# A change to a kernel

A Trainium2 kernel in Tile. Each change is traced through the code before it is run; then its result is given, and at the end why.

## The inputs

From the reference program:

~~~python
D_MODEL = 2048
BATCH = 1
SEQ = 256
DEPTH = 1
MLA_HEADS = 8
MLA_NOPE = 128
MLA_ROPE = 64
MLA_QK = MLA_NOPE + MLA_ROPE
MLA_V = 128
Q_LORA = 512
KV_LORA = 256
ROPE_THETA = 10000.0
Q_BLOCK = 128
ML_HEADS = 8
ML_DQK = 128
ML_DV = 128
ML_CONV = 4
ML_CHUNK = 64
F_BIAS_LO = 3.0
F_BIAS_HI = 6.0
MLA_W = MLA_HEADS * MLA_V
ML_W = ML_HEADS * ML_DV
N_GROUPS = 4
EXP_PER_GROUP = 8
N_EXPERTS = N_GROUPS * EXP_PER_GROUP
TOP_K = 2
D_FF_EXPERT = 512
EPS = 1e-6
IN_SIZES = (Q_LORA, KV_LORA, MLA_ROPE, 2 * ML_HEADS * ML_DQK, ML_HEADS * ML_DV, ML_W, ML_HEADS, ML_HEADS, D_MODEL, D_MODEL)
IN_COLS = Q_LORA + KV_LORA + MLA_ROPE + 2 * ML_HEADS * ML_DQK + ML_HEADS * ML_DV + ML_W + 2 * ML_HEADS + 2 * D_MODEL
kernel_name = "hybrid_mla_mlstm_hmoe_adaln"
~~~

The reference program's inputs, by name, type and shape:

~~~text
x: float32 [1, 256, 2048]
c: float32 [1, 2048]
positions: int32 [1, 256]
w_ada: float32 [1, 2048, 12288]
b_ada: float32 [1, 12288]
norm_mix_g: float32 [1, 2048]
w_in: float32 [1, 2048, 9040]
q_a_norm_g: float32 [1, 512]
w_uq: float32 [1, 512, 1536]
kv_a_norm_g: float32 [1, 256]
w_ukv: float32 [1, 256, 2048]
q_norm_g: float32 [1, 192]
k_norm_g: float32 [1, 192]
conv_w: float32 [1, 4, 2048]
conv_b: float32 [1, 2048]
b_mlstm_gates: float32 [1, 2, 8]
mlstm_norm_g: float32 [1, 1024]
w_proj_a: float32 [1, 1024, 2048]
w_proj_b: float32 [1, 1024, 2048]
w_out: float32 [1, 2048, 2048]
norm_ffn_g: float32 [1, 2048]
w_group: float32 [1, 2048, 4]
b_group: float32 [1, 4]
w_router: float32 [1, 2048, 32]
b_router: float32 [1, 32]
w_gate_e: float32 [1, 32, 2048, 512]
w_up_e: float32 [1, 32, 2048, 512]
w_down_e: float32 [1, 32, 512, 2048]
~~~

## The kernel

This version passes the check below. Parts that the changes do not touch are left out, as marked.

~~~python
from contextlib import ExitStack
import numpy as np
import concourse.bass as bass
import concourse.tile as tile
from concourse import mybir
from concourse._compat import with_exitstack
F32 = mybir.dt.float32
F32R = mybir.dt.float32r
I32 = mybir.dt.int32
U32 = mybir.dt.uint32
AF = mybir.ActivationFunctionType
ALU = mybir.AluOpType
AX = mybir.AxisListType
PSUM = bass.MemoryType.PSUM
P = 128
T = 256
D = 2048
KT = D // P
H = 8
EPS = 1e-6
NE = 32
NEG = -1.0e30
HEAD_QK = 4
A2_BUFS = 38
TURN = [4, 9]
B2 = 12
AHEAD = 6
ADA_NUM, ADA_DEN = 3, 7
GATE_AHEAD = 4
HEAD_N = 7 + HEAD_QK
def _slots(*spec):
    out, n = {}, 0
    for name, w in spec:
        out[name] = slice(n, n + w)
        n += w
    return out, n
COLS, NCOLS = _slots(("b_ada", 96), ("mix_g", 16), ("qa_g", 4), ("kva_g", 2), ("qn_g", 1), ("qr_g", 1), ("kn_g", 1),
                     ("kr_g", 1), ("conv_w", 64), ("conv_b", 16), ("ml_g", 8), ("ffn_g", 16), ("gate_b", 16),
                     ("route_b", 36), ("inv", 1), ("cond", 16))
CONST, NCONST = _slots(("ident", 128), ("ones", 128), ("ustrict", 128), ("iota1", 128), ("giota", 32), ("eiota", 32),
                       ("ltmask", 32), ("static", 32), ("ecol", 1), ("scol", 1))
MASKS, NMASKS = _slots(("causal", 128), ("mask_st", 384), ("upper", 256), ("rot", 128), ("dup", 128), ("sel8", 64))
DENSE = 0
HEAVY = [("dense", 0), ("dense", 1), ("dense", 2), ("stack", 3, 1), ("stack", 4, 1), ("stack", 5, 1), ("stack", 6, 1)]
LIGHT = [("stack", 15, 4), ("stack", 19, 4), ("stack", 23, 4), ("stack", 27, 4), ("stack", 7, 2), ("stack", 9, 2),
         ("stack", 11, 2), ("stack", 13, 2)]
@with_exitstack
def decoder_layer_kernel(ctx, tc, xT, c, pos, cols_d, const_d, mask_d, w_ada, w_head, w_half, w_blk, w_mlv, w_pa, w_pb, w_out,
                         w_uq, w_ukv, w_rt, w_gu, w_dn, outT, probe=lambda *a: None):
    nc = tc.nc
    act, vec, pe, pool = nc.scalar, nc.vector, nc.tensor, nc.gpsimd
    ctx.enter_context(tc.manual_schedule(engines={mybir.EngineType.SP}))
    keep = ctx.enter_context(tc.tile_pool(name="keep", bufs=1))
    psum = ctx.enter_context(tc.tile_pool(name="psum", bufs=8, space=PSUM))
    big = ctx.enter_context(tc.tile_pool(name="big", bufs=9))
    w4 = ctx.enter_context(tc.tile_pool(name="w4", bufs=3))
    def bank(name):
        return psum.tile([P, 512], F32, name=name, tag="bank")
    def u8(name, dt=F32):
        return big.tile([P, 2048], dt, name=name, tag="u8")
    def flat(x):
        return x.rearrange("p a t -> p (a t)")
    def by2(x):
        return x.rearrange("p (a t) -> p a t", t=T)
    xs = keep.tile([P, KT, T], F32, name="xs")
    cols = keep.tile([P, NCOLS], F32, name="cols")
    const = keep.tile([P, NCONST], F32, name="const")
    mod = keep.tile([P, 96], F32, name="mod")
    gs = keep.tile([P, 2, KT], F32, name="gs")
    bada1 = keep.tile([P, 96], F32, name="bada1")
    epsc = keep.tile([P, 1], F32, name="epsc")
    rstd2 = keep.tile([P, T], F32, name="rstd2")
    rtok = keep.tile([P, 2], F32, name="rtok")
    lgc = keep.tile([P, 36], F32, name="lgc")
    lg = keep.tile([P, 2, 40], F32, name="lg")
    def col(name, i=0, n=1, p0=0, p1=P):
        s = COLS[name].start + i
        return cols[p0:p1, s:s + n]
    def con(name, a=0, b=None, p1=P):
        s = CONST[name]
        return const[:p1, s.start + a:(s.stop if b is None else s.start + b)]
    ident, ones = con("ident"), con("ones")
    cond = u8("cond")
    nc.sync.dma_start(cond, c.to_broadcast([P, D]))
    nc.scalar.dma_start(cols, cols_d)
    nc.scalar.dma_start(const, const_d)
    act.activation(cond, cond, AF.Silu)
    for i in range(2):
        nc.sync.dma_start(xs[:, 8 * i:8 * i + 8], xT[:, 8 * i:8 * i + 8])
    vec.memset(epsc, EPS)
    pool.memset(lg, NEG)
    vec.tensor_scalar(bada1, col("b_ada", 0, 96), 1.0, None, op0=ALU.add)
    def ada(i):
        raw = u8("raw")
        nc.sync.dma_start(raw, w_ada[i])
        vec.scalar_tensor_tensor(raw, raw, 1.0, cond, op0=ALU.mult, op1=ALU.mult, accum_out=mod[:, i:i + 1])
    def ada_bias(a, b):
        vec.tensor_tensor(mod[:, a:b], mod[:, a:b], col("b_ada", a, b - a), op=ALU.add)
    def ada_gain(which, k0, k1, base, g):
        s = slice(base + k0, base + k1)
        if k1 - k0 == 1:
            vec.tensor_scalar(gs[:, which, k0:k1], mod[:, s], bada1[:, s], col(g, k0), op0=ALU.add, op1=ALU.mult)
        else:
            vec.tensor_tensor(gs[:, which, k0:k1], mod[:, s], bada1[:, s], op=ALU.add)
            vec.tensor_tensor(gs[:, which, k0:k1], gs[:, which, k0:k1], col(g, k0, k1 - k0), op=ALU.mult)
    def rsqrt(out, ssum, n):
        act.activation(out, ssum, AF.Ln, bias=epsc, scale=1.0 / n)
        act.activation(out, out, AF.Exp, scale=-0.5)
    phase_a = ExitStack()
    a1 = phase_a.enter_context(tc.tile_pool(name="a1", bufs=1))
    a2 = phase_a.enter_context(tc.tile_pool(name="a2", bufs=A2_BUFS))
    masks = a1.tile([P, NMASKS], F32, name="masks")
    nc.scalar.dma_start(masks, mask_d)
    def msk(name, a=0, b=None, p1=P):
        s = MASKS[name]
        return masks[:p1, s.start + a:(s.stop if b is None else s.start + b)]
    def t2(name, dt=F32):
        return a2.tile([P, 512], dt, name=name, tag="t2")
    def pair(name, dt=F32):
        return by2(t2(name, dt))
    def split(raw):
        n = raw.shape[-1]
        hi = w4.tile([P, 1024], F32R, name="whi", tag="whi")[:, :n]
        lo = w4.tile([P, 1024], F32R, name="wlo", tag="wlo")[:, :n]
        act.activation(hi, raw, AF.Copy)
        vec.tensor_tensor(lo, raw, hi.bitcast(F32), op=ALU.subtract)
        return hi, lo
    def split_act(src, name):
        hi, lo = pair(name + "h", F32R), pair(name + "l", F32R)
        act.activation(hi, src, AF.Copy)
        vec.tensor_tensor(lo, src, hi.bitcast(F32), op=ALU.subtract)
        return hi, lo
    def mm3(out, wh, wl, xh, xl, first, last):
        pe.matmul(out, wh, xh, start=first, stop=False)
        pe.matmul(out, wh, xl, start=False, stop=False)
        pe.matmul(out, wl, xh, start=False, stop=last)
    ssum = bank("ssum")
    acc = t2("acc")
    for i in range(8):
        sq = t2("sq") if i else acc
        act.activation(by2(sq), xs[:, 2 * i:2 * i + 2], AF.Square)
        if i:
            pool.tensor_tensor(acc, acc, sq, op=ALU.add)
    for j in range(2):
        pe.matmul(ssum[:, :T], ones, acc[:, j * T:(j + 1) * T], start=j == 0, stop=j == 1)
    rstd = t2("rstd")
    rsqrt(rstd[:, :T], ssum[:, :T], D)
    hh = [u8("hh", F32R).rearrange("p (k t) -> p k t", t=T) for _ in range(2)]
    hl = [u8("hl", F32R).rearrange("p (k t) -> p k t", t=T) for _ in range(2)]
    def hhk(k):
        return hh[k // 8][:, k % 8]
    def hlk(k):
        return hl[k // 8][:, k % 8]
    rest_ada = list(range(32, 48)) + list(range(64, 80)) + list(range(48, 64)) + list(range(80, 96))
    ada_done = {47: lambda: ada_bias(32, 48), 79: lambda: ada_gain(1, 0, KT, 64, "ffn_g"),
                63: lambda: ada_bias(48, 64), 95: lambda: ada_bias(80, 96)}
    side, pend = [], []
    ticks, headless = [0], [False]
    def step():
        while side:
            try:
                next(side[0])
                return
            except StopIteration:
                side.pop(0)
    def tick():
        ticks[0] += 1
        step()
        if headless[0] and rest_ada and (ticks[0] * ADA_NUM) // ADA_DEN > ((ticks[0] - 1) * ADA_NUM) // ADA_DEN:
            i = rest_ada.pop(0)
            ada(i)
            ada_done.get(i, lambda: None)()
    def emit():
        w, fn, after = pend.pop(0)
        fn(*w)
        if after:
            after()
        tick()
    def push(raw, fn, after=None):
        pend.append((split(raw), fn, after))
        if len(pend) > 1:
            emit()
    def flush():
        while pend:
            emit()
    def load(src):
        raw = u8("raw")
        nc.sync.dma_start(raw, src)
        return raw
    def push_block(raw, out, kt, xh, xl, after=None):
        for h in range(kt // 8):
            def fn(wh, wl, h=h):
                for k in range(8):
                    n = h * 8 + k
                    s = slice(k * P, (k + 1) * P)
                    mm3(out, wh[:, s], wl[:, s], xh(n), xl(n), n == 0, n == kt - 1)
            push(raw[:, h * 1024:(h + 1) * 1024], fn, after if h == kt // 8 - 1 else None)
    def evac(src, name, gain=None):
        t = t2(name)
        if gain:
            act.activation(t, src, AF.Identity, scale=col(gain))
        else:
            act.activation(t, src, AF.Copy)
        return by2(t)
    def square(src):
        t = t2("sq")
        act.activation(t, src, AF.Square)
        return by2(t)
# ... lines 209 to 211 left out
    def half_pair(src, half, after):
        raw = load(src[half])
        b = bank("hp")
        for i in range(2):
            push_block(raw[:, i * 1024:(i + 1) * 1024], b[:, i * T:(i + 1) * T], 8, lambda k: hhk(k + 8 * half),
                       lambda k: hlk(k + 8 * half), (lambda: after(b)) if i else None)
# ... lines 218 to 222 left out
                def fn(wh, wl, n0=g * 4 + q * 2):
                    for j in range(2):
                        n = n0 + j
                        k = n + 8 * half
                        ns = slice(j * 512, j * 512 + 512)
                        for tt in range(2):
                            ts = slice(tt * P, (tt + 1) * P)
                            pe.matmul(vb[tt], hhk(k)[:, ts], wh[:, ns], start=n == 0, stop=False)
                            pe.matmul(vb[tt], hlk(k)[:, ts], wh[:, ns], start=False, stop=False)
                            pe.matmul(vb[tt], hhk(k)[:, ts], wl[:, ns], start=False, stop=n == 7)
                push(raw[:, q * 1024:(q + 1) * 1024], fn, (lambda: after(vb)) if g == 1 and q == 1 else None)
            yield
    def keep_part(*keys):
        def after(bs):
            for key, b in zip(keys, bs if isinstance(bs, list) else [bs]):
                part[key] = t2("part")
                act.activation(part[key], b, AF.Copy)
        return after
    def add_part(*keys, then=None):
        def after(bs):
            for key, b in zip(keys, bs if isinstance(bs, list) else [bs]):
                vec.tensor_tensor(part[key], b, part[key], op=ALU.add)
            if then:
                then()
        return after
    def first_halves():
        for i in range(6):
            half_pair(w_half[i], 0, keep_part(("qk", i)))
            yield
        for nh in range(2):
            yield from v_half(nh, 0, keep_part(("v", nh, 0), ("v", nh, 1)))
        for i in range(4):
            half_pair(w_half[6 + i], 0, keep_part(("o", i)))
            yield
    trig = t2("trig")
    cs, sn = trig[:, :T], trig[:, T:]
    def rope_tables():
        pi = a2.tile([P, T], I32, name="pi", tag="t2")
# ... lines 261 to 276 left out
    def conv(i, src):
        if qk[i // 2] is None:
            qk[i // 2] = pair("qk")
        t = qk[i // 2]
        y = t[:, i % 2]
        act.activation(y, src, AF.Identity, bias=col("conv_b", i), scale=col("conv_w", 48 + i))
        for s in (1, 2, 3):
            vec.scalar_tensor_tensor(y[:, s:], src[:, :T - s], col("conv_w", 16 * (3 - s) + i), y[:, s:],
                                     op0=ALU.mult, op1=ALU.add)
        if i % 2:
            act.activation(t, t, AF.Silu)
    def head_out():
        cq.extend(evac(hb[i], "cq") for i in range(2))
        ckv.append(evac(hb[2], "ckv"))
        nar.append(t2("nar"))
        act.activation(nar[0][:, :T], hblk[6], AF.Copy)
        sqc.extend(square(hb[i]) for i in range(3))
        yield
        for i in range(HEAD_QK):
            conv(i, hblk[7 + i])
            yield
        tc.keep_in_program_order(act.activation(trig, trig, AF.Sin))
    def after_head():
        headless[0] = True
        side.extend([head_out(), lora_norm(), k_rope()])
    rope_tables()
    def conv_pair(i):
        for j in range(2):
            conv(HEAD_QK + 2 * i + j, part["qk", i][:, j * T:(j + 1) * T])
            yield
# ... lines 307 to 326 left out
    def rope(src, n):
        w = n * T
        rp = bank("rp")
        pe.matmul(rp[:, :w], msk("rot"), flat(src)[:, :w], start=True, stop=True)
        a, b = pair("ra"), pair("rb")
        for dst, s0, tr in ((a, src, cs), (b, by2(rp), sn)):
            vec.tensor_tensor(dst[:, :n], s0[:, :n], tr[:, None, :].to_broadcast([P, n, T]), op=ALU.mult)
        vec.tensor_tensor(a[:, :n], a[:, :n], b[:, :n], op=ALU.add)
        return a
    stat = {}
    SC = 192.0 ** -0.5
    def sel(h):
        return con("ident", h, h + 1, p1=8).to_broadcast([8, P])
    def head_stat(which, pr, sq, extra):
        for h in range(2):
            p0 = 64 * h
# ... lines 343 to 352 left out
    def q_rope(i):
        yield
        qr[i] = rope(qr[i], 2)
        yield
# ... lines 357 to 361 left out
                def fn(wh, wl, b=b):
                    for j in range(2):
                        for k in range(4):
                            s = slice(j * 512 + k * P, j * 512 + (k + 1) * P)
                            xh, xl = cn[k // 2]
                            mm3(b[:, j * T:(j + 1) * T], wh[:, s], wl[:, s], xh[:, k % 2], xl[:, k % 2], k == 0, k == 3)
                def after(b=b, ch=ch, half=half):
                    s = square(b)
                    if ch == 2:
                        qr[half], sqr[half] = evac(b, "qr", "qr_g"), s
                        side.append(q_rope(half))
                    else:
                        pr = 2 * ch + half
                        qn[pr] = evac(b, "qn", "qn_g")
                        side.append(head_stat("q", pr, s, sqr[pr // 2][:, pr % 2]))
                push(raw[:, half * 1024:(half + 1) * 1024], fn, after)
    def k_rope():
        kb = bank("kb")
        pe.matmul(kb[:, :T], msk("dup", p1=64), nar[0][0:64, :T], start=True, stop=True)
        kd = t2("kd")
        vec.tensor_scalar(kd[:, :T], kb[:, :T], col("kr_g"), None, op0=ALU.mult)
        act.activation(kd[:, T:], kb[:, :T], AF.Square)
        kro.append(None)
        kro.append(kd[:, T:])
        yield
        kro[0] = rope(by2(kd), 1)[:, 0]
        yield
    rq = a1.tile([P, 2, 8], F32, name="rq")
    def qk_scale():
        rows = []
        for which in "qk":
            r = a2.tile([8, T], F32, name="rrow", tag="t2")
# ... lines 394 to 398 left out
        for tt in range(2):
# ... lines 400 to 417 left out
            def fn(wh, wl, bs=bs):
                for i in range(4):
                    for k in range(2):
                        s = slice(i * 256 + k * P, i * 256 + (k + 1) * P)
                        mm3(bs[i // 2][:, (i % 2) * T:(i % 2 + 1) * T], wh[:, s], wl[:, s], xh[:, k], xl[:, k], k == 0, k == 1)
            def after(bs=bs, half=half):
                for i in range(2):
                    s = square(bs[i])
                    kn[2 * half + i] = evac(bs[i], "kn", "kn_g")
                    side.append(head_stat("k", 2 * half + i, s, kro[1]))
# ... lines 428 to 431 left out
            def fn(wh, wl, vb=vb):
                for k in range(2):
                    ns = slice(k * 512, k * 512 + 512)
                    for tt in range(2):
                        ts = slice(tt * P, (tt + 1) * P)
                        pe.matmul(vb[tt], xh[:, k, ts], wh[:, ns], start=k == 0, stop=False)
                        pe.matmul(vb[tt], xl[:, k, ts], wh[:, ns], start=False, stop=False)
                        pe.matmul(vb[tt], xh[:, k, ts], wl[:, ns], start=False, stop=k == 1)
            def after(vb=vb):
                row = []
                for tt in range(2):
                    v = t2("vv")
                    act.activation(v, vb[tt], AF.Copy)
                    row.append(v)
                vv.append(row)
            push(raw[:, nh * 1024:(nh + 1) * 1024], fn, after)
    def vslice(v, st, h):
        return v[h // 4][st][:, (h % 4) * P:(h % 4 + 1) * P]
    oT = [None] * 4
    def score(out, h, ts, ns):
        pr = h // 2
        pe.matmul(out, qn[pr][:, h % 2, ts], kn[pr][:, h % 2, ns], start=True, stop=False)
        pe.matmul(out, qr[pr // 2][:, pr % 2, ts], kr[pr][:, h % 2, ns], start=False, stop=True)
    def softmax(s, h0, nh, w, tt):
        sv = s.rearrange("p (h w) -> p h w", w=w)
        mx = a1.tile([P, 8], F32, name="mx", bufs=4)
        vec.tensor_reduce(mx[:, :nh], sv, axis=AX.X, op=ALU.max)
        vec.scalar_tensor_tensor(mx[:, :nh], mx[:, :nh], -1.0, rq[:, tt, h0:h0 + nh], op0=ALU.mult, op1=ALU.mult)
        for h in range(nh):
            act.activation(sv[:, h], sv[:, h], AF.Exp, bias=mx[:, h:h + 1], scale=rq[:, tt, h0 + h:h0 + h + 1],
                           accum_out=mx[:, 4 + h:5 + h])
        vec.reciprocal(mx[:, 4:4 + nh], mx[:, 4:4 + nh])
        vec.tensor_tensor(sv, sv, mx[:, 4:4 + nh, None].to_broadcast([P, nh, w]), op=ALU.mult)
        return sv
# ... lines 466 to 508 left out
    def ml_v():
        for nh in range(2):
            def then(nh=nh):
                mlv[nh] = [part["v", nh, 0], part["v", nh, 1]]
            for _ in v_half(nh, 1, add_part(("v", nh, 0), ("v", nh, 1), then=then)):
                pass
    ml = {}
    def ml_gates():
        li = a1.tile([P, 2, 8], F32, name="li")
        lf = a1.tile([P, 6, 16], F32, name="lf")
        gb = bank("gb")
        for tt in range(2):
# ... lines 521 to 530 left out
        act.activation(e, e, AF.Exp, scale=-1.0)
        vec.tensor_scalar(u, e, 1.0, None, op0=ALU.add)
# ... lines 533 to 535 left out
        vec.tensor_tensor(d, d, u, op=ALU.mult)
        vec.tensor_tensor(l, l, d, op=ALU.subtract)
        vec.tensor_scalar(f, f, 0.0, None, op0=ALU.min)
        vec.tensor_tensor(nlf, l, f, op=ALU.subtract)
# ... lines 540 to 551 left out
        cb = bank("cb")
# ... lines 553 to 555 left out
        acol = a1.tile([P, 2, 8], F32, name="acol")
        vec.tensor_tensor(acol, cb[:, 0:16].rearrange("p (a h) -> p a h", h=8), li, op=ALU.add)
        sc = [a2.tile([8, 384], F32, name=f"sc{i}", tag="t2") for i in range(2)]
# ... lines 559 to 565 left out
        m = a2.tile([8, 384], F32, name="mrow", tag="t2")
        vec.tensor_copy(m[:, 0:T], sc[i][:, P:])
        vec.tensor_copy(m[:, T:], sc[i][:, T:384])
        em = a2.tile([8, T], F32, name="em", tag="t2")
# ... lines 570 to 578 left out
    def ml_heads():
# ... lines 580 to 606 left out
        dn = a2.tile([8, T], F32, name="dn", tag="t2")
# ... lines 608 to 631 left out
    def pick(lst, i):
        return lambda k: lst[k // 2][i][:, k % 2]
    def pair_gemm(srcs, name, after):
        b = bank(name)
        for i in range(2):
            push_block(load(srcs[i]), b[:, i * T:(i + 1) * T], KT, hhk, hlk, (lambda: after(b)) if i else None)
    def proj_gemm(src, x, after):
        raw = load(src)
        b = bank("pjb")
        for i in range(2):
            push_block(raw[:, i * 1024:(i + 1) * 1024], b[:, i * T:(i + 1) * T], 8, pick(x, 0), pick(x, 1),
                       (lambda: after(b)) if i else None)
    firsts, n_first = first_halves(), 0
    for k in range(KT):
        ada(16 + k)
        ada(k)
# ... lines 648 to 651 left out
        hp = t2("hp")
        vec.scalar_tensor_tensor(hp[:, :T], xs[:, k], gs[:, 0, k:k + 1], rstd[:, :T], op0=ALU.mult, op1=ALU.mult)
        act.activation(hhk(k), hp[:, :T], AF.Identity, bias=mod[:, k:k + 1])
        vec.scalar_tensor_tensor(hlk(k), hp[:, :T], mod[:, k:k + 1], hhk(k).bitcast(F32), op0=ALU.add, op1=ALU.subtract)
        for j0, j1 in ((0, 6), (6, HEAD_N)):
            def fn(wh, wl, j0=j0, j1=j1, k=k):
                for j in range(j0, j1):
                    s = slice((j - j0) * P, (j - j0 + 1) * P)
                    mm3(hblk[j], wh[:, s], wl[:, s], hhk(k), hlk(k), k == 0 and j % 2 == 0,
                        k == KT - 1 and (j % 2 == 1 or j == HEAD_N - 1))
            push(raw[:, j0 * P:j1 * P], fn, after_head if k == KT - 1 and j1 == HEAD_N else None)
        while n_first < 14 * (k - 7) // 8:
            next(firsts)
            n_first += 1
    for _ in firsts:
        pass
    for i in range(6):
        half_pair(w_half[i], 1, add_part(("qk", i), then=lambda i=i: side.append(conv_pair(i))))
        if i == 3:
            q_gemm()
    kv_gemm()
    ml_v()
    side += [qk_scale(), attend(), ml_gates()]
    def gate_out(pr):
        def then():
            so[pr] = part["o", pr]
            act.activation(so[pr], so[pr], AF.Sigmoid)
        return add_part(("o", pr), then=then)
    for pr in range(4):
        half_pair(w_half[6 + pr], 1, gate_out(pr))
    flush()
    side.append(ml_heads())
    mixed, gated, mxs = [None] * 8, [None] * 8, [None] * 8
    def gate(i):
        store, pr = (mixed, i) if i < 8 else (gated, i - 8)
        def after(b):
            store[pr] = t2("mx")
            act.activation(store[pr], b, AF.Sigmoid)
        pair_gemm([w_blk[2 * i + j] for j in range(2)], "ga", after)
    def proj(i):
        pr = i % 8
        src, w = (oT, w_pa) if i < 8 else (hm, w_pb)
        def after(b):
            t = mixed[pr] if i < 8 else gated[pr]
            vec.tensor_tensor(t, b, t, op=ALU.mult)
            if i >= 8:
                vec.tensor_tensor(t, t, mixed[pr], op=ALU.add)
                mxs[pr] = split_act(by2(t), "mx")
        if pr == 0:
            while src[3] is None:
                step()
        proj_gemm(w[pr], src, after)
    for i in range(16 + GATE_AHEAD):
        if i < 16:
            gate(i)
        if i >= GATE_AHEAD:
            proj(i - GATE_AHEAD)
    probe("qn", *qn); probe("qr", *qr); probe("kn", *kn); probe("kr", *kr)
    probe("oTh", *[o[0] for o in oT]); probe("oTl", *[o[1] for o in oT])
    probe("qk", *qk)
    wr = a1.tile([P, KT * 36], F32, name="wr")
    nc.scalar.dma_start(wr, w_rt)
    accs = t2("accs")
    lb = bank("lb")
    last = {}
    ahead = []
    def prefetch():
        n = len(ahead)
        ahead.append(load(w_gu[DENSE, n] if n < 8 else w_dn[DENSE, n - 8]))
    for n in range(KT):
        b = bank("wo")
        def after(b=b, n=n):
            vec.scalar_tensor_tensor(xs[:, n], b[:, :T], mod[:, 32 + n:33 + n], xs[:, n], op0=ALU.mult, op1=ALU.add)
            sq = t2("sq") if n else accs
            act.activation(sq[:, :T], xs[:, n], AF.Square)
            if 0 < n < KT - 1:
                pool.tensor_tensor(accs[:, :T], accs[:, :T], sq[:, :T], op=ALU.add)
            xg = sq[:, T:]
            vec.tensor_scalar(xg, xs[:, n], gs[:, 1, n:n + 1], None, op0=ALU.mult)
            w = wr[:, n * 36:(n + 1) * 36]
            pe.matmul(lb[:, 64:100], mod[:, 48 + n:49 + n].to_broadcast([P, P]), w, start=n == 0, stop=False)
            for tt in range(2):
                ts = slice(tt * P, (tt + 1) * P)
                pe.matmul(lb[:, 128 + 64 * tt:164 + 64 * tt], xg[:, ts], w, start=False, stop=False)
                pe.matmul(lb[:, tt:tt + 1], sq[:, ts], ones[:, 0:1], start=False, stop=n == KT - 1 and tt == 1)
            last[0] = sq
        push_block(load(w_out[n]), b[:, :T], KT, pick(mxs, 0), pick(mxs, 1), after)
        if n >= KT - 6:
            prefetch()
    while len(ahead) < AHEAD:
        prefetch()
    flush()
    while rest_ada:
        tick()
    sb2 = bank("ss2")
    pe.matmul(sb2[:, :T], ones, accs[:, :T], start=True, stop=False)
    pe.matmul(sb2[:, :T], ones, last[0][:, :T], start=False, stop=True)
    rsqrt(rstd2, sb2[:, :T], D)
    rsqrt(rtok, lb[:, 0:2], D)
    vec.tensor_tensor(lgc, lb[:, 64:100], col("route_b", 0, 36), op=ALU.add)
    for tt in range(2):
        for dst, c0, c1 in ((0, 0, 4), (8, 4, 36)):
            o = 128 + 64 * tt
            vec.scalar_tensor_tensor(lg[:, tt, dst:dst + c1 - c0], lb[:, o + c0:o + c1], rtok[:, tt:tt + 1], lgc[:, c0:c1],
                                     op0=ALU.mult, op1=ALU.add)
    probe("hmh", *[o[0] for o in hm]); probe("hml", *[o[1] for o in hm])
    probe("mxh", *[o[0] for o in mxs]); probe("mxl", *[o[1] for o in mxs])
    probe("mod", mod); probe("x1", xs)
    phase_a.close()
    mo = ctx.enter_context(tc.tile_pool(name="mo", bufs=1, reuse_waits="tile"))
    big2 = ctx.enter_context(tc.tile_pool(name="big2", bufs=7, reuse_waits="tile"))
    b2 = ctx.enter_context(tc.tile_pool(name="b2", bufs=B2, reuse_waits="tile"))
    def s2(name, dt=F32):
        return b2.tile([P, 512], dt, name=name, tag="t2b")
    def v8(name, dt=F32):
        return big2.tile([P, 2048], dt, name=name, tag="u8b")
    turn = [0, 1, 9]
    def fetch(src):
        turn[0] += 1
        raw = v8("rawb") if (turn[0] * turn[1]) // turn[2] > ((turn[0] - 1) * turn[1]) // turn[2] else u8("raw")
        nc.sync.dma_start(raw, src)
        return raw
    def load_gu(e, ch):
        if isinstance(e, int):
            return ahead[ch] if ch < len(ahead) else fetch(w_gu[e, ch])
        return fetch(w_gu[bass.ds(e, 1), ch].rearrange("a p k -> p (a k)"))
    def load_dn(e, ch):
        if isinstance(e, int):
            return ahead[ch + 8] if ch + 8 < len(ahead) else fetch(w_dn[e, ch])
        return fetch(w_dn[bass.ds(e, 1), ch].rearrange("a p k -> p (a k)"))
    def small(name, shape, dt=F32):
        return mo.tile(shape, dt, name=name)
# ... lines 784 to 786 left out
    def ghk(k):
        return gh[k // 8][:, k % 8]
    def glk(k):
        return gl[k // 8][:, k % 8]
    def h2_tiles():
        for k in range(KT):
            hp = s2("hp")
            vec.scalar_tensor_tensor(hp[:, :T], xs[:, k], gs[:, 1, k:k + 1], rstd2, op0=ALU.mult, op1=ALU.mult)
            act.activation(hp[:, T:], hp[:, :T], AF.Identity, bias=mod[:, 48 + k:49 + k])
            act.activation(ghk(k), hp[:, :T], AF.Identity, bias=mod[:, 48 + k:49 + k])
            vec.tensor_tensor(glk(k), hp[:, T:], ghk(k).bitcast(F32), op=ALU.subtract)
            if k % 4 == 0:
                rb = [bank("rb") for _ in range(2)]
            for tt in range(2):
                pe.transpose(rb[tt][:, (k % 4) * P:(k % 4 + 1) * P], hp[:, T + tt * P:T + (tt + 1) * P], ident)
            if k % 4 == 3:
                s = slice((k - 3) * P, (k + 1) * P)
                act.activation(h2r[0][:, s], rb[0], AF.Copy)
                vec.tensor_copy(h2r[1][:, s], rb[1])
            yield
    R = {}
    def router():
        m8 = small("m8", [P, 2, 2, 8])
        i8 = small("i8", [P, 2, 2, 8], U32)
        f8 = small("f8", [P, 2, 2, 8])
        sc = small("sc", [P, 2, 8])
        ex = small("ex", [P, 2, 8])
        lm = small("lm", [P, 2, 32])
        for tt in range(2):
            vec.max(m8[:, 0, tt], lg[:, tt, 0:8])
            vec.max_index(i8[:, 0, tt], m8[:, 0, tt], lg[:, tt, 0:8])
        vec.tensor_copy(f8[:, 0], i8[:, 0])
        vec.tensor_scalar(sc[:, :, 0:1], m8[:, 0, :, 0:1], -1.0, None, op0=ALU.mult)
        for tt in range(2):
            act.activation(ex[:, tt], lg[:, tt, 0:8], AF.Exp, bias=sc[:, tt, 0:1], accum_out=sc[:, tt, 1:2])
        vec.reciprocal(sc[:, :, 1:2], sc[:, :, 1:2])
        for tt in range(2):
            vec.tensor_scalar(lm[:, tt], con("giota"), f8[:, 0, tt, 0:1], -NEG, op0=ALU.is_equal, op1=ALU.mult)
        vec.scalar_tensor_tensor(lm, lm, NEG, lg[:, :, 8:40], op0=ALU.add, op1=ALU.add)
        for tt in range(2):
            vec.max(m8[:, 1, tt], lm[:, tt])
            vec.max_index(i8[:, 1, tt], m8[:, 1, tt], lm[:, tt])
        vec.tensor_copy(f8[:, 1], i8[:, 1])
        vec.tensor_tensor(sc[:, :, 2:3], m8[:, 1, :, 1:2], m8[:, 1, :, 0:1], op=ALU.subtract)
        act.activation(sc[:, :, 3:4], sc[:, :, 2:3], AF.Exp)
        vec.tensor_scalar(sc[:, :, 4:5], sc[:, :, 3:4], 1.0, None, op0=ALU.add)
        vec.reciprocal(sc[:, :, 4:5], sc[:, :, 4:5])
        vec.tensor_tensor(sc[:, :, 5:6], sc[:, :, 1:2], sc[:, :, 4:5], op=ALU.mult)
        vec.tensor_tensor(sc[:, :, 6:7], sc[:, :, 5:6], sc[:, :, 3:4], op=ALU.mult)
        oh = small("oh", [P, 2, 2, 32])
        A = small("A", [P, 2, 32])
        cb = small("cb", [P, 2, 32])
        for tt in range(2):
            for j in range(2):
                vec.tensor_scalar(oh[:, j, tt], con("eiota"), f8[:, 1, tt, j:j + 1], None, op0=ALU.is_equal)
            vec.tensor_scalar(cb[:, tt], oh[:, 0, tt], sc[:, tt, 5:6], None, op0=ALU.mult)
            vec.scalar_tensor_tensor(cb[:, tt], oh[:, 1, tt], sc[:, tt, 6:7], cb[:, tt], op0=ALU.mult, op1=ALU.add)
        vec.tensor_tensor(A, oh[:, 0], oh[:, 1], op=ALU.add)
        probe("comb", cb)
        yield
        nb = bank("nb")
        for tt in range(2):
            pe.matmul(nb[:32, 0:32], ones[:, 0:32], A[:, tt], start=tt == 0, stop=tt == 1)
        for tt in range(2):
            pe.matmul(nb[:32, 32:33], A[:, tt], ones[:, 0:1], start=tt == 0, stop=tt == 1)
        cnt = small("cnt", [32, 33])
        rk = small("rk", [32, 64])
        rank = small("rank", [32, 1])
        perm = small("perm", [32, 32])
        vec.tensor_tensor(cnt[:, 0:32], nb[:32, 0:32], con("static", p1=32), op=ALU.add)
        vec.tensor_tensor(cnt[:, 32:33], nb[:32, 32:33], con("scol", p1=32), op=ALU.add)
        vec.scalar_tensor_tensor(rk[:, 0:32], cnt[:, 0:32], cnt[:, 32:33], con("ltmask", p1=32), op0=ALU.is_equal, op1=ALU.mult)
        vec.scalar_tensor_tensor(rk[:, 32:64], cnt[:, 0:32], cnt[:, 32:33], rk[:, 0:32], op0=ALU.is_gt, op1=ALU.add,
                                 accum_out=rank)
        vec.tensor_scalar(perm, con("eiota", p1=32), rank, None, op0=ALU.is_equal)
        yield
        ob = bank("ob")
        pe.matmul(ob[0:1, 0:32], con("ecol", p1=32), perm, start=True, stop=True)
        order = small("order", [1, 32], I32)
        vec.tensor_copy(order, ob[0:1, 0:32])
        R["order"] = order
        yield
        pb = bank("pb")
        us = con("ustrict")
        pe.matmul(pb[:, 0:32], us, A[:, 0], start=True, stop=True)
        pe.matmul(pb[:, 32:64], ones, A[:, 0], start=True, stop=False)
        pe.matmul(pb[:, 32:64], us, A[:, 1], start=False, stop=True)
        qp = small("qp", [P, 2, 2, 32])
        vec.scalar_tensor_tensor(qp[:, 0], pb[:, 0:64].rearrange("p (a e) -> p a e", e=32), 1.0, A, op0=ALU.add, op1=ALU.mult)
        vec.tensor_copy(qp[:, 1], cb)
        yield
        qT = small("qT", [32, 2, T])
        qb = bank("qb")
        for j in range(2):
            for tt in range(2):
                pe.transpose(qb[:32, j * T + tt * P:j * T + (tt + 1) * P], qp[:, j, tt], ident)
        act.activation(flat(qT), qb[:32], AF.Copy)
        yield
        qs = small("qs", [P, 2, 2, 32])
# ... lines 886 to 894 left out
    def expert(r):
        if r not in reg:
            reg[r] = nc.sync.value_load(R["order"][0:1, r:r + 1], min_val=0, max_val=NE - 1)
        return reg[r]
    def accumulate(d, src):
        vec.scalar_tensor_tensor(xs[:, d], src, mod[:, 80 + d:81 + d], xs[:, d], op0=ALU.mult, op1=ALU.add)
    def halves(raw):
        return [split(raw[:, i * 1024:(i + 1) * 1024]) for i in range(2)]
    def ahead1(gen):
        prev = None
        for item in gen:
            if prev is not None:
                yield prev
            prev = item
        yield prev
    def dense(e, weight_sel):
        gb = [bank("gu") for _ in range(4)]
        def gu():
            for ch in range(8):
                raw = load_gu(e(), ch)
                for a in range(2):
                    yield 2 * ch + a, split(raw[:, a * 1024:(a + 1) * 1024])
        for k, (wh, wl) in ahead1(gu()):
            for f in range(4):
                for u in range(2):
                    s = slice(u * 512 + f * P, u * 512 + (f + 1) * P)
                    mm3(gb[f][:, u * T:(u + 1) * T], wh[:, s], wl[:, s], ghk(k), glk(k), k == 0 and u == 0,
                        k == KT - 1 and u == 1)
            yield 0.5
        cw = bank("cw")
        pe.matmul(cw[:, :T], weight_sel(), R["qT"][:, 1], start=True, stop=True)
        wt = s2("wt")
        act.activation(wt[:, :T], cw[:, :T], AF.Copy)
        at = []
        for f2 in range(2):
            t = s2("at")
            for j in range(2):
                dst = t[:, j * T:(j + 1) * T]
                g = gb[2 * f2 + j]
                act.activation(dst, g[:, :T], AF.Silu)
                vec.tensor_tensor(dst, g[:, T:], dst, op=ALU.mult)
                vec.tensor_tensor(dst, dst, wt[:, :T], op=ALU.mult)
            th, tl = s2("ath", F32R), s2("atl", F32R)
            act.activation(th, t, AF.Copy)
            vec.tensor_tensor(tl, t, th.bitcast(F32), op=ALU.subtract)
            at.append((th, tl))
        yield "act"
        def dn():
            for ch in range(4):
                raw = load_dn(e(), ch)
                for a in range(2):
                    yield 2 * ch + a, split(raw[:, a * 1024:(a + 1) * 1024])
# ... lines 947 to 961 left out
    def prep(r0, E):
        C = P // E
        qs = R["qs"]
        G = s2("G")
        gt = [G[:, tt * P:(tt + 1) * P] for tt in range(2)]
        gw = [G[:, T + tt * P:T + (tt + 1) * P] for tt in range(2)]
        for tt in range(2):
# ... lines 969 to 973 left out
        cb = bank("cb")
        for tt in range(2):
            pe.transpose(cb[:, tt * P:(tt + 1) * P], gw[tt], ident)
        gT = s2("gT", F32R)
        wc = mo.tile([P, 1], F32, name="wc", bufs=3)
        vec.tensor_reduce(wc, cb[:, :T], axis=AX.X, op=ALU.add)
        vec.tensor_scalar(gT[:, :T], cb[:, :T], 0.0, None, op0=ALU.is_gt)
        xg = [u8("xg", F32 if E > 1 else F32R) for _ in range(1 if E > 1 else 2)]
        for q in range(4):
# ... lines 983 to 989 left out
            if E == 1:
                vec.tensor_tensor(xg[1][:, s], b, xg[0][:, s].bitcast(F32), op=ALU.subtract)
        return xg, gT, wc
    def mm_wide(out, xh, xl, wh, wl, first, last):
        pe.matmul(out, xh, wh, start=first, stop=False)
        pe.matmul(out, xl, wh, start=False, stop=False)
        pe.matmul(out, xh, wl, start=False, stop=last)
    pre = {}
    def stack(r0, E):
        C = P // E
        xg, gT, wc = pre[r0]
        es = [expert(r0 + j) for j in range(E)]
        gu = [bank("gu") for _ in range(2)]
        def gu_chunks():
            for ch in range(8):
                raws = [load_gu(e, ch) for e in es]
                for a in range(2):
                    yield 2 * ch + a, ([split(raws[0][:, a * 1024:(a + 1) * 1024])] if E == 1 else
                                       [r[:, a * 1024:(a + 1) * 1024] for r in raws])
        for k, ws in ahead1(gu_chunks()):
            for u in range(2):
                us = slice(u * 512, (u + 1) * 512)
                if E == 1:
                    ks = slice(k * P, (k + 1) * P)
                    mm_wide(gu[u], xg[0][:, ks], xg[1][:, ks], ws[0][0][:, us], ws[0][1][:, us], k == 0, k == KT - 1)
                else:
                    for j in range(E):
                        pe.matmul(gu[u][j * C:(j + 1) * C, :], xg[0][:, k * P + j * C:k * P + (j + 1) * C], ws[j][:, us],
                                  start=k == 0, stop=k == KT - 1)
            yield 0.5 * E
        s = s2("s")
        act.activation(s, gu[0], AF.Silu)
        vec.scalar_tensor_tensor(s, gu[1], wc, s, op0=ALU.mult, op1=ALU.mult)
        yield "act"
        ab = bank("ab")
        for f in range(4):
            pe.transpose(ab[:, f * P:(f + 1) * P], s[:, f * P:(f + 1) * P], ident)
        aT = [s2("aT", F32 if E > 1 else F32R) for _ in range(1 if E > 1 else 2)]
        act.activation(aT[0], ab, AF.Copy)
        if E == 1:
            vec.tensor_tensor(aT[1], ab, aT[0].bitcast(F32), op=ALU.subtract)
        def dn_chunks():
            for ch in range(4):
                raws = [load_dn(e, ch) for e in es]
                yield ch, ([halves(raws[0])] if E == 1 else raws)
        def finish(ch, yb):
            yh, yl = s2("yh", F32R), s2("yl", F32R)
            act.activation(yh, yb, AF.Copy)
            vec.tensor_tensor(yl, yb, yh.bitcast(F32), op=ALU.subtract)
            return ch, yh, yl
        def combine(ch, yh, yl):
            for pr in range(2):
                ob = bank("ob")
                for i in range(2):
                    ds_ = slice((2 * pr + i) * P, (2 * pr + i + 1) * P)
                    o = ob[:, i * T:(i + 1) * T]
                    pe.matmul(o, yh[:, ds_], gT[:, :T], start=True, stop=False)
                    pe.matmul(o, yl[:, ds_], gT[:, :T], start=False, stop=True)
                for i in range(2):
                    accumulate(4 * ch + 2 * pr + i, ob[:, i * T:(i + 1) * T])
        done = None
        for ch, ws in dn_chunks():
            yb = bank("yb")
            for f in range(4):
                fs = slice(f * P, (f + 1) * P)
                if E == 1:
                    wh, wl = ws[0][f // 2]
                    o = slice((f % 2) * 512, (f % 2 + 1) * 512)
                    mm_wide(yb, aT[0][:, fs], aT[1][:, fs], wh[:, o], wl[:, o], f == 0, f == 3)
                else:
# ... lines 1060 to 1063 left out
                combine(*done)
            done = finish(ch, yb)
            yield E
        combine(*done)
    route, tiles = router(), h2_tiles()
    first = dense(lambda: DENSE, lambda: con("ident", DENSE, DENSE + 1, p1=32).to_broadcast([32, P]))
    started = 0.0
    probe("h2T", *gh)
    for i in range(max(KT, 8)):
        next(route, None)
        if i < KT:
            next(tiles)
        if i in (7, 11, 15):
            started += next(first)
    def unit(u):
        if u[0] == "dense":
            r = u[1]
            return dense(lambda: expert(r), lambda: R["perm"][:, r:r + 1].to_broadcast([32, P]))
        return stack(u[1], u[2])
    def stream(units, gen=None):
        ready = lambda u: u[0] == "dense" or u[1] in pre
        for i in range(-1 if gen else 0, len(units)):
            if i >= 0:
                if not ready(units[i]):
                    pre[units[i][1]] = prep(*units[i][1:])
                gen = unit(units[i])
            for what in gen:
                if what != "act":
                    yield what
                elif i + 1 < len(units) and not ready(units[i + 1]):
                    pre[units[i + 1][1]] = prep(*units[i + 1][1:])
    heavy, light = stream(HEAVY, first), stream(LIGHT)
    n_heavy, n_light = 12.0 * (1 + len(HEAVY)), 12.0 * sum(u[2] for u in LIGHT)
    done_h, done_l = started, 0.0
    while heavy or light:
        if heavy and (not light or done_h / n_heavy <= done_l / n_light):
            got = next(heavy, None)
            done_h += got or 0
# ... lines 1102 to 1108 left out
    for i in range(4):
        nc.sync.dma_start(outT[:, 4 * i:4 * i + 4], xs[:, 4 * i:4 * i + 4])
_TWO_PI = 2.0 * np.pi
C1 = 6.28125
C2 = float(np.float32(np.floor((_TWO_PI - C1) * 2.0 ** 21) / 2.0 ** 21))
C3 = float(np.float32(_TWO_PI - C1 - C2))
def _constants():
    k = np.zeros((P, NCONST), np.float32)
    m = np.zeros((P, NMASKS), np.float32)
    def put(name, a):
        a = np.asarray(a, np.float32)
        dst, where = (k, CONST) if name in CONST else (m, MASKS)
        dst[:a.shape[0], where[name]] = a
    i = np.arange(P)
    tri = (i[:, None] <= i[None, :]).astype(np.float32)
    caus = np.where(i[None, :] <= i[:, None], 0.0, NEG)
    put("ident", np.eye(P))
    put("ones", np.ones((P, P)))
    put("causal", caus)
    put("mask_st", np.concatenate([caus.T, np.zeros((P, P)), caus.T], 1))
    put("upper", np.concatenate([tri, np.ones((P, P))], 1))
    put("ustrict", i[:, None] < i[None, :])
    rot = np.zeros((P, P))
# ... lines 1132 to 1137 left out
    put("sel8", np.tile(np.eye(8).reshape(1, 64), (P, 1)))
    put("iota1", np.tile(i + 1, (P, 1)))
    e = np.arange(NE)
    put("giota", np.tile(e // 8, (P, 1)))
    put("eiota", np.tile(e, (P, 1)))
    put("ltmask", e[None, :] < e[:, None])
    st = np.where(e == DENSE, -1.0e6, 0.0)
    put("static", np.tile(st, (NE, 1)))
# ... lines 1146 to 1148 left out
def _layout(v):
# ... lines 1150 to 1152 left out
    def blocks(w, nb=1):
        k, n = w.shape
        a = w.reshape(k // P, P, n // (P * nb), nb, P).transpose(2, 1, 3, 0, 4)
        return np.ascontiguousarray(a).reshape(n // (P * nb), P, -1)
# ... lines 1157 to 1172 left out
    wr = pk(np.concatenate([f("w_group")[0], f("w_router")[0]], 1))
# ... lines 1174 to 1178 left out
    def put(name, a):
        cols[:, COLS[name]] = a
# ... lines 1181 to 1195 left out
    put("inv", np.tile(inv, 4)[:, None])
# ... lines 1197 to 1217 left out
def kernel(**inputs):
# ... lines 1219 to 1222 left out
    for name, a in _layout(inputs).items():
        a = np.ascontiguousarray(a)
        arrays[f"in_{name}_dram"] = a
        args.append(nc.dram_tensor(f"in_{name}_dram", a.shape, mybir.dt.from_np(a.dtype), kind="ExternalInput").ap())
    args.append(nc.dram_tensor("out_0_dram", (P, KT, T), F32, kind="ExternalOutput").ap())
# ... lines 1228 to 1233 left out
~~~

## The check

Each version is built for the chip and then run in the instruction-level simulator with its race detector on. The run must end, and the outputs must be finite and agree with the reference within bounds. A version can fail by a data race, a semaphore race, a deadlock, NaN or inf, wrong values, a read of memory that it has not written, or a refusal by the build. The simulator fills memory that was never written with NaN and refuses most reads of bytes that still belong to an earlier tile. Tile gives a tile its slot at its first write; tiles of one tag take their slots in the order in which the code first writes them, while other ready work may be reordered; a deadlock over slots is found when the kernel is built.

## Change 1, to the kernel above

~~~diff
--- before.py
+++ after.py
@@ -21,7 +21,7 @@
 NE = 32
 NEG = -1.0e30
 HEAD_QK = 4
-A2_BUFS = 38
+A2_BUFS = 34
 TURN = [4, 9]
 B2 = 12
 AHEAD = 6
@@ -70,8 +70,8 @@
     bada1 = keep.tile([P, 96], F32, name="bada1")
     epsc = keep.tile([P, 1], F32, name="epsc")
     rstd2 = keep.tile([P, T], F32, name="rstd2")
-    rtok = keep.tile([P, 2], F32, name="rtok")
-    lgc = keep.tile([P, 36], F32, name="lgc")
+    lsb = keep.tile([36, T], F32, name="lsb")
+    lcol = keep.tile([36, 1], F32, name="lcol")
     lg = keep.tile([P, 2, 40], F32, name="lg")
     def col(name, i=0, n=1, p0=0, p1=P):
         s = COLS[name].start + i
@@ -718,6 +718,9 @@
     def prefetch():
         n = len(ahead)
         ahead.append(load(w_gu[DENSE, n] if n < 8 else w_dn[DENSE, n - 8]))
+    def logit(n, xg):
+        yield
+        pe.matmul(lb[:36, :T + 1], wr[:, n * 36:(n + 1) * 36], xg[:, :T + 1], start=n == 0, stop=n == KT - 1)
     for n in range(KT):
         b = bank("wo")
         def after(b=b, n=n):
@@ -726,15 +729,11 @@
             act.activation(sq[:, :T], xs[:, n], AF.Square)
             if 0 < n < KT - 1:
                 pool.tensor_tensor(accs[:, :T], accs[:, :T], sq[:, :T], op=ALU.add)
-            xg = sq[:, T:]
-            vec.tensor_scalar(xg, xs[:, n], gs[:, 1, n:n + 1], None, op0=ALU.mult)
-            w = wr[:, n * 36:(n + 1) * 36]
-            pe.matmul(lb[:, 64:100], mod[:, 48 + n:49 + n].to_broadcast([P, P]), w, start=n == 0, stop=False)
-            for tt in range(2):
-                ts = slice(tt * P, (tt + 1) * P)
-                pe.matmul(lb[:, 128 + 64 * tt:164 + 64 * tt], xg[:, ts], w, start=False, stop=False)
-                pe.matmul(lb[:, tt:tt + 1], sq[:, ts], ones[:, 0:1], start=False, stop=n == KT - 1 and tt == 1)
+            xg = t2("xg")
+            vec.tensor_scalar(xg[:, :T], xs[:, n], gs[:, 1, n:n + 1], None, op0=ALU.mult)
+            pool.tensor_copy(xg[:, T:T + 1], mod[:, 48 + n:49 + n])
             last[0] = sq
+            side.append(logit(n, xg))
         push_block(load(w_out[n]), b[:, :T], KT, pick(mxs, 0), pick(mxs, 1), after)
         if n >= KT - 6:
             prefetch()
@@ -747,13 +746,11 @@
     pe.matmul(sb2[:, :T], ones, accs[:, :T], start=True, stop=False)
     pe.matmul(sb2[:, :T], ones, last[0][:, :T], start=False, stop=True)
     rsqrt(rstd2, sb2[:, :T], D)
-    rsqrt(rtok, lb[:, 0:2], D)
-    vec.tensor_tensor(lgc, lb[:, 64:100], col("route_b", 0, 36), op=ALU.add)
-    for tt in range(2):
-        for dst, c0, c1 in ((0, 0, 4), (8, 4, 36)):
-            o = 128 + 64 * tt
-            vec.scalar_tensor_tensor(lg[:, tt, dst:dst + c1 - c0], lb[:, o + c0:o + c1], rtok[:, tt:tt + 1], lgc[:, c0:c1],
-                                     op0=ALU.mult, op1=ALU.add)
+    while side:
+        step()
+    act.activation(lcol, lb[:36, T:T + 1], AF.Copy)
+    vec.tensor_tensor(lsb, lb[:36, :T], rstd2[:36], op=ALU.mult)
+    vec.tensor_scalar(lsb, lsb, lcol, None, op0=ALU.add)
     probe("hmh", *[o[0] for o in hm]); probe("hml", *[o[1] for o in hm])
     probe("mxh", *[o[0] for o in mxs]); probe("mxl", *[o[1] for o in mxs])
     probe("mod", mod); probe("x1", xs)
@@ -806,6 +803,13 @@
             yield
     R = {}
     def router():
+        tb = bank("tb")
+        for tt in range(2):
+            pe.transpose(tb[:, tt * P:tt * P + 36], lsb[:, tt * P:(tt + 1) * P], con("ident", 0, 36, p1=36))
+        tv = tb[:, 0:T].rearrange("p (a c) -> p a c", c=P)
+        rb = col("route_b", 0, 36)
+        vec.tensor_tensor(lg[:, :, 0:4], tv[:, :, 0:4], rb[:, None, 0:4].to_broadcast([P, 2, 4]), op=ALU.add)
+        vec.tensor_tensor(lg[:, :, 8:40], tv[:, :, 4:36], rb[:, None, 4:36].to_broadcast([P, 2, 32]), op=ALU.add)
         m8 = small("m8", [P, 2, 2, 8])
         i8 = small("i8", [P, 2, 2, 8], U32)
         f8 = small("f8", [P, 2, 2, 8])
@@ -816,10 +820,6 @@
             vec.max(m8[:, 0, tt], lg[:, tt, 0:8])
             vec.max_index(i8[:, 0, tt], m8[:, 0, tt], lg[:, tt, 0:8])
         vec.tensor_copy(f8[:, 0], i8[:, 0])
-        vec.tensor_scalar(sc[:, :, 0:1], m8[:, 0, :, 0:1], -1.0, None, op0=ALU.mult)
-        for tt in range(2):
-            act.activation(ex[:, tt], lg[:, tt, 0:8], AF.Exp, bias=sc[:, tt, 0:1], accum_out=sc[:, tt, 1:2])
-        vec.reciprocal(sc[:, :, 1:2], sc[:, :, 1:2])
         for tt in range(2):
             vec.tensor_scalar(lm[:, tt], con("giota"), f8[:, 0, tt, 0:1], -NEG, op0=ALU.is_equal, op1=ALU.mult)
         vec.scalar_tensor_tensor(lm, lm, NEG, lg[:, :, 8:40], op0=ALU.add, op1=ALU.add)
@@ -827,22 +827,13 @@
             vec.max(m8[:, 1, tt], lm[:, tt])
             vec.max_index(i8[:, 1, tt], m8[:, 1, tt], lm[:, tt])
         vec.tensor_copy(f8[:, 1], i8[:, 1])
-        vec.tensor_tensor(sc[:, :, 2:3], m8[:, 1, :, 1:2], m8[:, 1, :, 0:1], op=ALU.subtract)
-        act.activation(sc[:, :, 3:4], sc[:, :, 2:3], AF.Exp)
-        vec.tensor_scalar(sc[:, :, 4:5], sc[:, :, 3:4], 1.0, None, op0=ALU.add)
-        vec.reciprocal(sc[:, :, 4:5], sc[:, :, 4:5])
-        vec.tensor_tensor(sc[:, :, 5:6], sc[:, :, 1:2], sc[:, :, 4:5], op=ALU.mult)
-        vec.tensor_tensor(sc[:, :, 6:7], sc[:, :, 5:6], sc[:, :, 3:4], op=ALU.mult)
         oh = small("oh", [P, 2, 2, 32])
         A = small("A", [P, 2, 32])
         cb = small("cb", [P, 2, 32])
         for tt in range(2):
             for j in range(2):
                 vec.tensor_scalar(oh[:, j, tt], con("eiota"), f8[:, 1, tt, j:j + 1], None, op0=ALU.is_equal)
-            vec.tensor_scalar(cb[:, tt], oh[:, 0, tt], sc[:, tt, 5:6], None, op0=ALU.mult)
-            vec.scalar_tensor_tensor(cb[:, tt], oh[:, 1, tt], sc[:, tt, 6:7], cb[:, tt], op0=ALU.mult, op1=ALU.add)
         vec.tensor_tensor(A, oh[:, 0], oh[:, 1], op=ALU.add)
-        probe("comb", cb)
         yield
         nb = bank("nb")
         for tt in range(2):
@@ -866,6 +857,20 @@
         vec.tensor_copy(order, ob[0:1, 0:32])
         R["order"] = order
         yield
+        vec.tensor_scalar(sc[:, :, 0:1], m8[:, 0, :, 0:1], -1.0, None, op0=ALU.mult)
+        for tt in range(2):
+            act.activation(ex[:, tt], lg[:, tt, 0:8], AF.Exp, bias=sc[:, tt, 0:1], accum_out=sc[:, tt, 1:2])
+        vec.reciprocal(sc[:, :, 1:2], sc[:, :, 1:2])
+        vec.tensor_tensor(sc[:, :, 2:3], m8[:, 1, :, 1:2], m8[:, 1, :, 0:1], op=ALU.subtract)
+        act.activation(sc[:, :, 3:4], sc[:, :, 2:3], AF.Exp)
+        vec.tensor_scalar(sc[:, :, 4:5], sc[:, :, 3:4], 1.0, None, op0=ALU.add)
+        vec.reciprocal(sc[:, :, 4:5], sc[:, :, 4:5])
+        vec.tensor_tensor(sc[:, :, 5:6], sc[:, :, 1:2], sc[:, :, 4:5], op=ALU.mult)
+        vec.tensor_tensor(sc[:, :, 6:7], sc[:, :, 5:6], sc[:, :, 3:4], op=ALU.mult)
+        for tt in range(2):
+            vec.tensor_scalar(cb[:, tt], oh[:, 0, tt], sc[:, tt, 5:6], None, op0=ALU.mult)
+            vec.scalar_tensor_tensor(cb[:, tt], oh[:, 1, tt], sc[:, tt, 6:7], cb[:, tt], op0=ALU.mult, op1=ALU.add)
+        probe("comb", cb)
         pb = bank("pb")
         us = con("ustrict")
         pe.matmul(pb[:, 0:32], us, A[:, 0], start=True, stop=True)
~~~

### Trace

1. The hunks, in order.
 - `A2_BUFS` 38 to 34: pool `a2`, tag "t2", slots of 2 KiB per partition.
 - `keep`: `rtok` and `lgc` go; `lsb` [36,256] and `lcol` [36,1] come.
 - New generator `logit(n, xg)`: one matmul into `lb[:36, :257]`.
 - `after`: three kinds of matmul go; `xg` becomes its own t2 tile, its column 256 is filled by the pool engine, and a generator is appended to `side`.
 - After the loop: `side` is drained, then `lcol` and `lsb` are formed.
 - `router`: bank `tb`, two transposes, two adds into `lg`.
 - `router`: the softmax weights and `cb` move behind `R["order"]`.

2. Order of the `logit` matmuls. `side` is FIFO and `step` calls `next(side[0])`. `after(0)` appends, and the `tick` in the same `emit` reaches the bare `yield`. The next `emit` (first half of n=1) ticks again: the matmul for n=0 issues with `start=True`, StopIteration pops it. Middle trip n=7: `push_block` with kt=16 pushes two halves, so there are two ticks per n and one generator is drained per n. For n=15 the matmul has `stop=True` and comes from `while rest_ada: tick()` or from `while side: step()`, both before `act.activation(lcol, lb[:36, T:T + 1], AF.Copy)`. If `ml_heads` still has steps left, it stands in front and only delays them. FIFO keeps n ascending; closed.

3. Shapes and flags of that matmul. The stationary operand is `wr[:, n*36:(n+1)*36]`, [128,36]; the moving one is `xg[:, :257]`, [128,257] F32; the output is 36 partitions by 257 columns, 1028 bytes, inside one 2 KiB bank. Only one accumulation group now lives in `lb`, so one start is enough: the Trainium skill's PSUM page has the first matmul clear the written bits over the bank and quadrants, 36 partitions rounding to two quadrants. Rows 36 to 63 are never read.

4. Who fills `xg`? `vec.tensor_scalar(xg[:, :T], ...)` writes columns 0..255 and `pool.tensor_copy(xg[:, T:T + 1], mod[:, 48 + n:49 + n])` writes column 256. Both operands of the pool copy are SBUF, legal for that engine. Column 48+n of `mod` was read at the same point of the program by the removed matmul, so its `ada` writer precedes it in program order in both versions. Every byte the matmul reads is written.

5. Is the value the same? Old: logit = `lb` dot × `rtok` + (shift dot + bias). New: `rstd2` comes from the `ones` matmul, so every partition carries the token's rstd along the free axis, and `rstd2[:36]` matches `lsb` [36,256]. `lcol` is the shift dot, added per partition. The bias is added after the transpose. `accs` plus `last[0]` still sum all sixteen squares: n=0 is `accs` itself, 1..14 are added on pool, 15 comes through the second matmul. Algebra agrees.

6. `tb`: the transpose input is `lsb[:, tt*P:(tt+1)*P]`, [36,128], with identity [36,36] and output [128,36] at columns 0..35 and 128..163. The view `tv` is read only at 0:4 and 4:36 of each 128, all written. `lg` columns 4..7 keep NEG from `pool.memset(lg, NEG)`. Each add has one PSUM input.

7. The moved softmax. Outside the moved block, `sc` and `ex` are not read, and `cb` is read first by `vec.tensor_copy(qp[:, 1], cb)`, after the block. `m8`, `oh` are not rewritten meanwhile. `A` still depends on `oh` only. The yields are unchanged in number, so the 16 calls of `next(route, None)` reach the same places.

8. Now the slots. Does tag "t2" fit in 34 when attention begins? Side order is FIFO: the conv pairs and head statistics, then `side += [qk_scale(), attend(), ml_gates()]`, and `ml_heads()` after `flush()`. Tiles already written by then and still to be read:
 - `qn`: 4 from `evac(b, "qn", "qn_g")`; `qr`: 2 (outputs of `rope`); `kn`: 4.
 - `vv`: two rows of two, 4.
 - `qk`: 16 convolutions, two per pair, 8. Their consumer is presumably `ml_heads`, as `conv` only fills them.
 - `part["v", nh, tt]`: 4, handed to `mlv`.
 - `part["o", pr]`: 4, which become `so`; these were first written in `first_halves`.
 That is 4+2+4+4+8+4+4 = 30.

9. What else sits there? `score` reads `kr[pr][:, h % 2, ns]` for four pairs. Where `kr` is written is left out (`head_stat`, `qk_scale` or `attend`). If in `head_stat` or `qk_scale` with a tile of tag t2 per pair, that makes 34. If it is made per pair in `attend`, the source `kro[0]`, a tile returned by `rope`, stays alive, making 31.

10. Next demand. `qk_scale` makes `r = a2.tile([8, T], F32, name="rrow", tag="t2")` twice. First case: 34 held, and `rrow` is the 35th. Second case: 31+2 = 33, then at least one `kr`, a softmax tile, its transposed copy and the `oT` hi/lo pair, some of them together (the row for q may be free by then). Either way the demand looks to exceed 34 while fitting 38 closely.

11. Can any holder be released meanwhile? `qn`, `kn`, `vv` leave only after `attend`, whose softmax reads `rq[:, tt, h0:h0 + nh]`, presumably formed from `rrow`. `qk`, `v` and `o` leave in `ml_heads`, which needs t2 tiles of its own (`dn`, and `sc`, `m`, `em` in `ml_gates`) that are first written after attention's. Since the slots of one tag are handed out in written order, later work cannot go around a blocked `rrow` or softmax tile. A holder waiting on a tile that waits on the holder is a cycle. The uncertainty is the tags and lifetimes in the omitted lines.

12. Space elsewhere. `a2` shrinks by 4 × 2048 = 8192 bytes and `keep` grows by about 1028 − 152 bytes; phase A is smaller overall. The later pools grow by the small `keep` increase only. In the `w_out` loop the sixteen `mxs` tiles, `accs`, a few `sq` and `xg` stay well below 34.

13. Weighing. The router rewrite traces correctly. The cut from 38 to 34 slots meets some 30 to 34 long-lived tiles at the start of attention, with row and softmax tiles still to come; the expected first failure is a slot cycle found at build. A pass would need the omitted attention code to hold fewer t2 tiles than this count suggests.

Verdict before the run: it deadlocks (chance of passing: 36 in 100).

### Result

The version deadlocked.

~~~text
DeadlockException: Deadlock detected!
Tile rrow_3379 (needed by I-3380, InstActivation from kernel.py::394) is waiting for a slot of tag 't2' of pool 'a2' (bufs=34); all of that tag's slots are held by kn_2570, kn_2574, kn_2613, kn_2617, mx_3245, mx_3377, nar_1695, part_1335, part_1337, part_1464, part_1466, part_1571, part_1643, part_1770, part_1844, qk_1734, qk_1805, qk_2047, qk_2120, qk_2198, qk_2279, qk_2811, qk_2873, qn_2277, qn_2317, qn_2355, qn_2393, ra_2014, ra_2397, ra_2467, vv_2642, vv_2644, vv_2666, vv_2668.
Tile whi_3643 (needed by I-3645, InstActivation from kernel.py::125) is waiting for a slot of tag 'whi' (without tag= or offset=, a tile's tag is its name) of pool 'w4' (bufs=3); all of that tag's slots are held by whi_3505, whi_3547, whi_3597.
Tile raw_4023 (needed by I-4024, InstDMACopy from kernel.py::95) is waiting for a slot of tag 'u8' of pool 'big' (bufs=9); all of that tag's slots are held by cond_80, hh_127, hh_128, hl_129, hl_130, raw_3595, raw_3687, raw_3771, raw_3945.
If the tiles on a line above must be live at the same time, raise bufs= for their tag or give some of them another tag.
  line 1233, in kernel: with tile.TileContext(nc) as tc:
~~~

## Trying a fix

Steps 8, 10 and 11 found this: `rrow_3379` is the 35th tile for `bufs=34`. The 34 holders are step 8's 30 (two `ra` are `qr`), plus the third `ra`, `nar_1695`, `mx_3245` and `mx_3377`. `A2_BUFS = 34` set it off; the live tiles need 38 restored.

~~~diff
--- before.py
+++ after.py
@@ -22,5 +22,5 @@
 NEG = -1.0e30
 HEAD_QK = 4
-A2_BUFS = 34
+A2_BUFS = 38
 TURN = [4, 9]
 B2 = 12
~~~

Change 1 leaves the attention code alone, and 38 slots carried it before, so the waits on `whi` and `raw` should clear too. The later `xg` tiles meet far fewer holders. The risk is space: `a2` regains 8192 bytes per partition while `keep` stays about 876 larger than in the passing version. The printed tiles of phase A come to roughly 207000 bytes, below the usable 208 KiB, but any left-out tiles of `a1` would be uncounted. A pass is likely. Chance of passing: 87 in 100.

The patched version passed the check.

The run confirms that the router rewrite builds and agrees with the reference at `A2_BUFS = 38`, and that `a2` and the larger `keep` fit; it was not run on a chip. The patch cures the shortage and gives up the change's four-slot cut. "the live tiles need 38 restored" claims too much: 34 fails and 38 passes, while 35 to 37 were not run.

## Why change 1 failed

Slots of one tag are given in the order in which the code first writes its tiles, and a slot is free only after its holder's last use. By the printed code, `score` still has to read `qn`, `qr` and `kn`, and left-out lines of `qk_scale` likely scale `kn` and form `kr` from `rrow` first, so these holders wait on the tile that waits for them. `A2_BUFS = 38`, four above the holders, protected these lines before the change.

On a chip. The build stops while the instructions are being ordered, so no program exists and nothing reaches a chip.

The trace in hindsight. Steps 8 and 10 decided it: step 8's 30 long-lived tiles match the message, and step 10 names `rrow` as the tile lacking a slot. At least two counts are false. Step 9's "making 31" is 34: `nar` and two gate tiles `mx` are missing. Step 10's "31+2 = 33" fails with it, since the first `rrow` is already the 35th. Step 9's other case, a `kr` tile per pair, is settled only for tiles written before `rrow`: none is in the list, but one first written later in `qk_scale` would not show there. Step 11 rested on left-out lines and a guess that the holders wait on `rrow`; the deadlock bears that out. Steps 2 to 7, on the router, are not tested by the failed build; the patched version keeps the same router lines and passed, which bears out their conclusion.

To carry over. When a change lowers the `bufs` of a shared tag, count, at each later first write of the tag, every tile already written and still to be read, including single tiles such as `nar` and tiles from work interleaved ahead, such as the gates' `mx`. A full tag alone only makes the next tile wait; it deadlocks when no holder's last use can come without that tile or one behind it.
